# A change to a kernel

A Trainium2 kernel in raw Bass. Each change is traced through the code before it is run; then its result is given, and at the end why.

## The inputs

From the reference program:

~~~python
D_MODEL = 1024
BATCH = 1
SEQ = 512
DEPTH = 1
DEC_BATCH = 8
DEC_SEQ = 4
PAST_LEN = 4096
PAGE_SIZE = 128
D_MIX = D_MODEL
D_POOL = D_MIX // 2
D_CONV = D_MIX - D_POOL
POOL_WINDOWS = (2, 4, 8, 16)
N_POOL_GROUPS = len(POOL_WINDOWS)
POOL_GROUP = D_POOL // N_POOL_GROUPS
POOL_STATE = max(POOL_WINDOWS) - 1
N_CONV_HEADS = 8
CONV_W = 3
CONV_STATE = CONV_W - 1
D_IN = D_POOL + 3 * D_CONV
N_EXPERTS = 32
TOP_K = 4
D_FF = D_MODEL
SWIGLU_LIMIT = 7.0
SWIGLU_ALPHA = 1.702
MOE_BLOCK = 128
EPS = 1e-5
kernel_name = "hybrid_pool_shortconv_moe_adaln_step"
_drawn_inputs = setup_inputs
def setup_inputs(seed: int = 0) -> dict:
    key = jax.random.key(seed)
    ks = jax.random.split(key, 26)
    f32 = jnp.float32
    nrm = lambda k, shape, s: (jax.random.normal(k, shape, f32) * s)
    L = DEPTH
    return {
        "x_prompt": nrm(ks[0], (BATCH, SEQ, D_MODEL), 1.0),
        "x_sample": nrm(ks[1], (DEC_BATCH, DEC_SEQ, D_MODEL), 1.0),
        "state_pool": nrm(ks[2], (L, DEC_BATCH, POOL_STATE, D_POOL), 1.0),
        "state_conv": nrm(ks[3], (L, DEC_BATCH, CONV_STATE, D_CONV), 1.0),
        "c_prompt": nrm(ks[4], (BATCH, D_MODEL), 1.0),
        "c_sample": nrm(ks[5], (DEC_BATCH, D_MODEL), 1.0),
        "norm1": 1.0 + nrm(ks[6], (L, D_MODEL), 0.02),
        "norm2": 1.0 + nrm(ks[7], (L, D_MODEL), 0.02),
        "w_ada": nrm(ks[8], (L, D_MODEL, 6 * D_MODEL), 0.5 * D_MODEL ** -0.5),
        "b_ada": nrm(ks[9], (L, 6 * D_MODEL), 0.02),
        "w_in": nrm(ks[10], (L, D_MODEL, D_IN), D_MODEL ** -0.5),
        "w_pool": nrm(ks[11], (L, N_POOL_GROUPS, POOL_GROUP, POOL_GROUP), POOL_GROUP ** -0.5),
        "pool_scale": 1.0 + nrm(ks[12], (L, D_POOL), 0.1),
        "w_conv": nrm(ks[13], (L, CONV_W, D_CONV), CONV_W ** -0.5),
        "w_out": nrm(ks[14], (L, D_MIX, D_MODEL), D_MIX ** -0.5),
        "w_router": nrm(ks[15], (L, D_MODEL, N_EXPERTS), D_MODEL ** -0.5),
        "b_router": nrm(ks[16], (L, N_EXPERTS), 0.01),
        "w_gate": nrm(ks[17], (L, N_EXPERTS, D_MODEL, D_FF), D_MODEL ** -0.5),
        "b_gate": nrm(ks[18], (L, N_EXPERTS, D_FF), 0.02),
        "w_up": nrm(ks[19], (L, N_EXPERTS, D_MODEL, D_FF), D_MODEL ** -0.5),
        "b_up": nrm(ks[20], (L, N_EXPERTS, D_FF), 0.02),
        "w_down": nrm(ks[21], (L, N_EXPERTS, D_FF, D_MODEL), D_FF ** -0.5),
        "b_down": nrm(ks[22], (L, N_EXPERTS, D_MODEL), 0.02),
        "final_norm": 1.0 + nrm(ks[23], (D_MODEL,), 0.02),
    }
def setup_inputs(seed=0):
    import zlib
    import numpy as np
    out = dict(_drawn_inputs(seed))
    spreads = {}
    factors = {'norm2': 3.49,
     'b_router': 5.018,
     'b_gate': 8.0,
     'b_up': 8.0,
     'b_down': 28.159,
     'final_norm': 8.446}
    for name, (base, spread) in spreads.items():
        noise = np.random.default_rng([zlib.crc32(name.encode()), seed]).standard_normal(out[name].shape)
        drawn = base * np.exp(spread * noise) if base else spread * noise
        out[name] = __import__('jax').numpy.asarray(drawn.astype(out[name].dtype))
    for name, factor in factors.items():
        out[name] = (out[name] * factor).astype(out[name].dtype)
    return out
~~~

## The kernel

This version passes the check below. Parts that the changes do not touch are left out, as marked.

~~~python
from contextlib import ExitStack
import concourse.bass as bass
from concourse import mybir
ALU = mybir.AluOpType
ACT = mybir.ActivationFunctionType
AX = mybir.AxisListType
F32 = mybir.dt.float32
F32R = mybir.dt.float32r
BF16 = mybir.dt.bfloat16
I32 = mybir.dt.int32
U32 = mybir.dt.uint32
P = 128
D = 1024
KT = D // P
SEQ = 512
DEC_B, DEC_T = 8, 4
NS = DEC_B * DEC_T
PT = SEQ // P
TT = PT + 1
NTOK = SEQ + NS
NC = 1 + DEC_B
# ... lines 22 to 26 left out
E = 32
TOPK = 4
LIMIT = 7.0
ALPHA = 1.702
EPS = 1e-5
HALF = 512
CW = 256
ADA_CH = 6 * D // CW
IN_CH = 4 * DP // CW
OUT_CH = D // CW
DENSE_CH = ADA_CH + IN_CH + OUT_CH
# ... lines 38 to 46 stand in the diff
SH1, SC1, G1, SH2, SC2, G2 = range(PARTS)
# ... lines 48 to 54 stand in the diff
                y_prompt, y_sample, new_pool_prompt, new_conv_prompt, new_pool_sample, new_conv_sample):
    h2_dram = nc.dram_tensor("h2_rows", (NTOK, D), F32).ap()
    y_dram = nc.dram_tensor("expert_rows", (ROWS, D), F32).ap()
    top = ExitStack()
    with top:
        def sem(name):
            return top.enter_context(nc.semaphore(name))
        def keep(name, shape, dt=F32):
            return top.enter_context(nc.sbuf_tensor(name, shape, dt))
        psum = [top.enter_context(nc.psum_tensor(f"acc{i}", [P, 2, HALF], F32)) for i in range(4)]
        acc_g, acc_u, acc_y, tp = psum
# ... lines 66 to 72 stand in the diff
        rank_m = keep("rank_m", [P, TT, E + 1])
# ... lines 74 to 86 stand in the diff
        ov_base = keep("ov_base", [P, MAX_OV])
        sel_p = keep("sel_p", [P, Q, P])
# ... lines 89 to 92 left out
        raw_loaded = [sem(f"raw_loaded{s}") for s in range(SLOTS)]
        part = ExitStack()
        def sb(name, shape, dt=F32):
            return part.enter_context(nc.sbuf_tensor(name, shape, dt))
# ... lines 97 to 100 left out
        junk = sb("junk", [P, D])
# ... lines 102 to 113 left out
        g1_bc = sb("g1_bc", [P, D])
        c_rows = g1_bc[0:NC, :]
# ... lines 116 to 122 stand in the diff
        wpool_sb = sb("wpool_sb", [P, GR, P])
        wr_sb = sb("wr_sb", [P, KT, E])
# ... lines 125 to 147 left out
        small = [sb(f"small{i}", [P, E]) for i in range(3)]
# ... lines 149 to 163 left out
        bias_loaded = sem("bias_loaded")
# ... lines 165 to 202 left out
        bias_ready = sem("bias_ready")
# ... lines 204 to 214 left out
        IN_COL = [0, 1, 4, 5, 6, 7, 2, 3]
        at = {key: n for n, key in enumerate(order)}
        assert len(order) == DENSE_CH and DENSE_CH % SLOTS == 0
        def dense_src(kind, k):
            if kind == "out":
                return w_out[0].rearrange("(c k p) n -> c p k n", k=KC, p=P)[k]
            w, col = (w_ada[0], k) if kind == "ada" else (w_in[0], IN_COL[k])
# ... lines 222 to 227 left out
        def expert_src(kind, e, c):
            w = {"g": w_gate, "u": w_up, "d": w_down}[kind]
# ... lines 230 to 236 stand in the diff
        block = part.enter_context(nc.Block())
        @block.sync
        def _(sp):
            sp.dma_start(c_rows[0:1, :], c_prompt).then_inc(c_loaded, 16)
            sp.dma_start(c_rows[1:NC, :], c_sample).then_inc(c_loaded, 16)
            sp.dma_start(x_sb[:, 0:PT, :], x_prompt[0].rearrange("(t p) d -> p t d", p=P)).then_inc(x_loaded, 16)
            sp.dma_start(x_sb[0:NS, PT, :], x_sample.rearrange("b t d -> (b t) d")).then_inc(x_loaded, 16)
            for n, (kind, k) in enumerate(order):
                if n >= SLOTS:
                    sp.wait_ge(*used(n - SLOTS))
                sp.dma_start(chunk_view(n), dense_src(kind, k)).then_inc(raw_loaded[n % SLOTS], 16)
                if n == SLOTS - 1:
                    sp.wait_ge(rows_cleared, 4)
                    for q in range(Q):
                        lo_, hi_ = q * CPAD, q * CPAD + NC
# ... lines 252 to 282 left out
        def _(pool):
            def step(ins):
                step.n += 1
                ins.then_inc(pool_step, 1)
                pool.wait_ge(pool_step, step.n)
# ... lines 288 to 293 left out
            step(pool.affine_select(out=ident[:, :], in_=ident[:, :], compare_op=ALU.not_equal, fill=1.0,
                                    base=0, pattern=[[-1, P]], channel_multiplier=1))
            step(pool.memset(sel_p[:, :, :], 1.0))
            step(pool.affine_select(out=sel_p[:, :, :], in_=sel_p[:, :, :], compare_op=ALU.is_equal, fill=0.0,
                                    base=0, pattern=[[-CPAD, Q], [0, P]], channel_multiplier=1))
            step(pool.memset(sel_s[:, :, :], 1.0))
            for q in range(Q):
                v = sel_s[:, q, :].rearrange("p (s t) -> p s t", t=DEC_T)
                step(pool.affine_select(out=v, in_=v, compare_op=ALU.is_equal, fill=0.0, base=-1 - CPAD * q,
                                        pattern=[[-1, DEC_B], [0, DEC_T]], channel_multiplier=1))
# ... lines 304 to 311 left out
            step(pool.affine_select(out=tri[:, :], in_=tri[:, :], compare_op=ALU.is_gt, fill=0.0,
                                    base=0, pattern=[[1, P]], channel_multiplier=-1))
            step(pool.memset(ones_bf[:, :], 1.0))
            step(pool.memset(ones_e[:, :], 1.0))
            for out_, pat in ((iota_m, P), (iota_e, E), (iota_j, MAX_OV)):
                step(pool.iota(out_[:, :], pattern=[[1, pat]], base=0, channel_multiplier=0,
                               allow_small_or_imprecise_dtypes=True))
            step(pool.iota(p_col[:, :], pattern=[[0, 1]], base=0, channel_multiplier=1,
                           allow_small_or_imprecise_dtypes=True))
            step(pool.iota(tok_bf[:, :, 0], pattern=[[P, TT]], base=0, channel_multiplier=0,
# ... lines 322 to 334 stand in the diff
                    .then_inc(state_stored, 16)
            pool.wait_ge(so_ready, 2)
# ... lines 337 to 344 left out
        def _(act):
# ... lines 346 to 354 left out
            def square(t, done):
                r = norm_rows(t)
                if not (done == 0 and t == 0):
                    act.wait_ge(act_step, done * TT + t)
# ... lines 359 to 363 left out
                square(t, 0)
            act.wait_ge(act_step, TT)
# ... lines 366 to 373 stand in the diff
                      tp[:, :, :].rearrange("p b (k n) -> p (b k) n", n=P)[:, :, 0:r])
            for t in range(TT):
# ... lines 376 to 379 left out
            act.activation(uext_s[:, :, :, 0:PAST], tp[:, 0, 0:GR * n].rearrange("p (g s r) -> p g s r", g=GR, r=PAST),
                           ACT.Copy).then_inc(new_packed, 1)
            n = DEC_B * CPAST
            act.activation(vext_s[:, :, :, 0:CPAST],
                           tp[:, 1, 0:GR * n].rearrange("p (g s r) -> p g s r", g=GR, r=CPAST),
                           ACT.Copy).then_inc(new_packed, 1)
# ... lines 386 to 393 left out
            def leave(f, dst, dst_s):
# ... lines 395 to 397 left out
                act.activation(dst_s, z_sample[f % 2], ACT.Copy).then_inc(z_evac, 1)
            def by_seq(t_):
# ... lines 400 to 406 stand in the diff
                leave(GR + g, gate_c[:, g, 0:SEQ], by_seq(gate_c[:, g, SEQ:NTOK]))
            empty("g1", g1_bc[:, :], whole)
            leave(3 * GR, gate_b[:, 0, 0:SEQ], by_seq(gate_b[:, 0, SEQ:NTOK]))
            leave(3 * GR + 1, gate_b[:, 1, 0:SEQ], by_seq(gate_b[:, 1, SEQ:NTOK]))
# ... lines 411 to 417 stand in the diff
                act.activation(mix_t[:, g, 0:SEQ], pm_p[g], ACT.Identity, scale=par[:, g:g + 1]).then_inc(pm_ready, 1)
            empty("s2", a2_bc[:, 1, :], whole)
# ... lines 420 to 425 left out
            def states(i0):
                for i in (i0, i0 + 1):
                    act.wait_ge(tp_full, TP[f"so{i0 // 2}"] + 1)
                    act.activation(state_o[i], tp[0:state_o[i].shape[0], i % 2, :], ACT.Copy).then_inc(so_ready, 1)
# ... lines 430 to 460 left out
        def _(dve):
            def step(ins):
                step.n += 1
                ins.then_inc(dve_step, 1)
                dve.wait_ge(dve_step, step.n)
# ... lines 466 to 519 left out
            for g, w in enumerate(WINDOWS):
# ... lines 521 to 526 left out
                dve.tensor_tensor(pooled[:, g, 0:w - 1], s[:, PAST:PAST + w - 1], uext[:, g, PAST:PAST + w - 1],
                                  ALU.subtract).then_inc(pooled_ready, 1)
# ... lines 529 to 536 stand in the diff
                dve.wait_ge(z_done, f + 1)
                dve.wait_ge(z_evac, 2 * 2 * GR)
# ... lines 539 to 617 left out
            dve.tensor_tensor(gates[:, :, :], top_v[:, :, 0:TOPK], top_v[:, :, 0:1].to_broadcast([P, TT, TOPK]),
                              ALU.subtract).then_inc(shifted, 1)
# ... lines 620 to 626 left out
            incl, nb, ov_incl = [t_[:, :] for t_ in small]
            step(dve.tensor_tensor_scan(incl, ones_e[:, :], cnt[:, :], 0.0, ALU.mult, ALU.add))
# ... lines 629 to 645 stand in the diff
            step(dve.tensor_tensor(ov_cmp, ov_incl.unsqueeze(1).to_broadcast([P, MAX_OV, E]),
                                   iota_j[:, :].unsqueeze(2).to_broadcast([P, MAX_OV, E]), ALU.is_le))
            step(dve.tensor_reduce(ov_expert[:, :], ov_cmp, AX.X, ALU.add))
            step(dve.tensor_scalar(ov_expert[:, :], ov_expert[:, :], float(E - 1), None, ALU.min))
            step(dve.tensor_copy(ov_expert_i[:, :], ov_expert[:, :]))
# ... lines 651 to 657 stand in the diff
            step(dve.tensor_tensor(gates[:, :, :], gates[:, :, :],
                                   e_sum[:, :].unsqueeze(2).to_broadcast([P, TT, TOPK]), ALU.mult))
        @block.tensor
        def _(pe):
            def chunk(kind, k):
                n = at[(kind, k)]
                pe.wait_ge(raw_loaded[n % SLOTS], 16 * (n // SLOTS + 1))
# ... lines 665 to 674 left out
            def spread(samples, p, dst):
                sel, r = (sel_s, NS) if samples else (sel_p, P)
# ... lines 677 to 831 left out
        NCH = 3 * MCH
        TOTAL = E * NCH
        def pos(i, c):
            if isinstance(i, int) and i == 0:
                return c
            if isinstance(i, int) and i == E:
                return NCH * E - MCH + c - 2 * MCH
# ... lines 839 to 845 stand in the diff
            base = (DENSE_CH + pos(1, c)) // SLOTS + 1
            return (i - 1) * (16 * NCH // SLOTS) + 16 * base
# ... lines 848 to 889 stand in the diff
            y_copied = sem("y_copied")
            rows_filled = sem("rows_filled")
# ... lines 892 to 897 stand in the diff
                def load(i, c):
# ... lines 899 to 905 stand in the diff
                    load(0, c)
                with sp.Fori(1, E) as i:
# ... lines 908 to 912 left out
            def _(pool):
                pool.memset(rows[:, :], 0.0).then_inc(rows_filled, 1)
                pool.wait_ge(rows_filled, 1)
                def gather(e):
                    pool.wait_ge(id_ready, e + 1)
                    if not (isinstance(e, int) and e == 0):
                        pool.wait_ge(row_tp, e)
                    if not isinstance(e, int):
                        pool.nop(nofuse=True)
                    pool.indirect_dma_start(rows[:, :], None, h2_dram,
                                            bass.IndirectOffsetOnAxis(ap=row_id[:, 0:1], axis=0),
                                            bounds_check=NTOK - 1, oob_is_err=False).then_inc(row_gathered, 16)
                def scatter(e):
                    pool.wait_ge(y_copied, e + 1)
# ... lines 927 to 953 stand in the diff
                with pool.Fori(2, E - 1) as i:
                    step(i)
# ... lines 956 to 1167 stand in the diff
                turn_rows(1)
                gate_up(1)
                down(1)
                with pe.Fori(2, E - 1) as i:
                    gate_up(i)
                    down(i)
# ... lines 1174 to 1180 stand in the diff
            def sb(name, shape, dt=F32):
                return extra.enter_context(nc.sbuf_tensor(name, shape, dt))
            rows = sb("ov_rows", [P, D])
            ht = sb("ov_ht", [P, D])
            at_ = sb("ov_at", [P, D])
            g_sb = sb("ov_g", [P, D])
            s_sb = sb("ov_s", [P, D])
            u_sb = sb("ov_u", [P, D])
            y_sb = sb("ov_y", [P, D])
            member = sb("ov_member", [P, TT, P], BF16)
            row_id = sb("ov_row_id", [P, 1], U32)
            y_idx = sb("ov_y_idx", [P, 1], U32)
# ... lines 1193 to 1199 stand in the diff
            ov_id = sem("ov_id")
            ov_gathered = sem("ov_gathered")
# ... lines 1202 to 1260 left out
            def _(dve):
                CHAIN = 7
                def body(j):
                    k = 0
                    def step(ins):
                        nonlocal k
                        k += 1
                        ins.then_inc(ov_chain, 1)
                        dve.wait_ge(ov_chain, CHAIN * j + k)
# ... lines 1270 to 1275 left out
                    step(dve.tensor_scalar(past_end[:, :], cnt[:, bass.ds(e, 1)], row_rank[:, 0:1], float(SKIP),
                                           ALU.is_le, ALU.mult))
# ... lines 1278 to 1284 stand in the diff
                                             in1=past_end[:, :], op0=ALU.add, op1=ALU.add).then_inc(ov_id, 1)
                    dve.wait_ge(ov_mm, NCH * j + MCH)
                    dve.tensor_scalar(g_sb[:, :], g_ps, LIMIT, None, ALU.min).then_inc(ov_g, 1)
                    dve.wait_ge(ov_mm, NCH * j + 2 * MCH)
# ... lines 1289 to 1291 left out
                    dve.scalar_tensor_tensor(out=u_sb[:, :], in0=u_sb[:, :], scalar=1.0, in1=g_sb[:, :],
                                             op0=ALU.add, op1=ALU.mult).then_inc(ov_act, 1)
# ... lines 1294 to 1332 left out
        with ExitStack() as final:
            def sb(name, shape, dt=F32):
                return final.enter_context(nc.sbuf_tensor(name, shape, dt))
# ... lines 1336 to 1381 left out
                def step(ins):
                    step.n += 1
                    ins.then_inc(fin_step, 1)
                    dve.wait_ge(fin_step, step.n)
# ... lines 1386 to 1460 left out
~~~

## The check

Each version is built for the chip and then run in the instruction-level simulator with its race detector on. The run must end, and the outputs must be finite and agree with the reference within bounds. A version can fail by a data race, a semaphore race, a deadlock, NaN or inf, wrong values, a read of memory that it has not written, or a refusal by the build. The simulator fills memory that was never written with NaN and refuses most reads of bytes that still belong to an earlier tile.

## Change 1, to the kernel above

~~~diff
--- before.py
+++ after.py
@@ -38,9 +38,12 @@
 SLOTS = 6
 KC = 2
 MCH = KT // KC
-SPLIT = 4
 SLOT_F = KC * D
-MAX_OV = TOPK * NTOK // P - 1
+TB = 32
+CAP = 3 * TB
+BSPLIT = 3
+ACOL = HALF + CW
+MAX_OV = TOPK * NTOK // (CAP + 1)
 Q = 4
 QW = D // Q
 PARTS = 6
@@ -48,7 +51,7 @@
 CPAD = P // Q
 ROWS = TOPK * NTOK
 SKIP = 1 << 20
-EXTRA = -(-NTOK // P) - 1
+EXTRA = -(-(NTOK - CAP) // P)
 def hybrid_step(nc, x_prompt, x_sample, state_pool, state_conv, c_prompt, c_sample, norm1, norm2,
                 w_ada, b_ada, w_in, w_pool, pool_scale, w_conv, w_out, w_router, b_router,
                 w_gate, b_gate, w_up, b_up, w_down, b_down, final_norm,
@@ -66,7 +69,7 @@
         raw = [keep(f"raw{s}", [P, SLOT_F]) for s in range(SLOTS)]
         x_sb = keep("x_sb", [P, TT, D])
         mod = keep("mod", [P, PARTS * QW])
-        bias_t = [keep(f"bias_{m}", [2 * E, D], F32R) for m in ("gate", "up", "down")]
+        bias_t = [keep(f"bias_{m}", [BSPLIT * E, D], BF16) for m in ("gate", "up", "down")]
         ident = keep("ident", [P, P])
         iota_m = keep("iota_m", [P, P])
         p_col = keep("p_col", [P, 1])
@@ -74,13 +77,14 @@
         cnt = keep("cnt", [P, E])
         start = keep("start", [P, E])
         skip = keep("skip", [P, E + 1])
-        y_row = keep("y_row", [P, E])
+        y_row = keep("y_row", [P, E, 2])
+        place = keep("place", [P, 4])
         slot_f = keep("slot_f", [P, TT, TOPK])
         slot_i = keep("slot_i", [P, TT, TOPK], U32)
         gates = keep("gates", [P, TT, TOPK])
         tok_bf = keep("tok_bf", [P, TT, 2], BF16)
-        expert_id2 = keep("expert_id2", [2 * E, E + 1])
-        pmod = keep("pmod", [2 * E, 1])
+        expert_id3 = keep("expert_id3", [BSPLIT * E, E + 1])
+        pmod = keep("pmod", [BSPLIT * E, 1])
         n_ov_i = keep("n_ov_i", [P, 1], I32)
         ov_expert = keep("ov_expert", [P, MAX_OV])
         ov_expert_i = keep("ov_expert_i", [P, MAX_OV], I32)
@@ -116,7 +120,7 @@
         g1_bc_s = sb("g1_bc_s", [NS, D])
         a2_bc = sb("a2_bc", [P, 2, D])
         a2_bc_s = gate_c[0:NS, :, :].rearrange("p g n -> p (g n)")[:, 0:2 * D].rearrange("p (a n) -> p a n", a=2)
-        b_raw = [a2_bc[0:2 * E, 0, :], a2_bc[0:2 * E, 1, :], junk[0:2 * E, :]]
+        b_raw = [a2_bc[0:BSPLIT * E, 0, :], a2_bc[0:BSPLIT * E, 1, :], junk[0:BSPLIT * E, :]]
         cols = sb("cols", [P, 2, KT // Q, Q, CPAD])
         par = sb("par", [P, 4 * GR])
         par_rows = sb("par_rows", [4 * GR, P])
@@ -230,7 +234,7 @@
             rows = w[0].rearrange("e (c k p) n -> e c p k n", k=KC, p=P)
             return rows[e, c] if isinstance(e, int) else rows[bass.ds(e, 1), c].rearrange("a p k n -> (a p) k n")
         FIRST_STREAM = [("g", 0, c) for c in range(MCH)] + [("u", 0, c) for c in range(MCH)]
-        POOL_STEPS = 21
+        POOL_STEPS = 20 + BSPLIT + 4 * Q
         CONSTS = 21
         def norm_rows(t):
             return P if t < PT else NS
@@ -322,13 +326,18 @@
                            allow_small_or_imprecise_dtypes=True))
             step(pool.iota(tok_bf[:, :, 1], pattern=[[0, TT]], base=0, channel_multiplier=1,
                            allow_small_or_imprecise_dtypes=True))
-            step(pool.iota(expert_id2[:, :], pattern=[[1, E + 1]], base=0,
+            step(pool.iota(expert_id3[:, :], pattern=[[1, E + 1]], base=0,
                            channel_multiplier=0, allow_small_or_imprecise_dtypes=True))
-            for half in range(2):
-                ins = pool.iota(pmod[half * E:(half + 1) * E, :], pattern=[[0, 1]], base=0,
-                                channel_multiplier=1, allow_small_or_imprecise_dtypes=True)
-                if half:
-                    step(ins)
+            for g in range(BSPLIT):
+                step(pool.iota(pmod[g * E:(g + 1) * E, :], pattern=[[0, 1]], base=0,
+                               channel_multiplier=1, allow_small_or_imprecise_dtypes=True))
+            for g in range(Q):
+                lo_, hi_ = g * TB, (g + 1) * TB
+                for col, base in ((0, TB * (g // 2)), (1, 2 * TB)):
+                    step(pool.iota(place[lo_:hi_, col:col + 1], pattern=[[0, 1]], base=base,
+                                   channel_multiplier=1, allow_small_or_imprecise_dtypes=True))
+                step(pool.memset(place[lo_:hi_, 2:3], float(g % 2)))
+                step(pool.memset(place[lo_:hi_, 3:4], float(g)))
             assert step.n == POOL_STEPS, step.n
             for s in range(DEC_B):
                 pool.dma_start(new_pool_sample[0, s, 0:PAST - DEC_T, :], state_pool[0, s, DEC_T:PAST, :])\
@@ -366,8 +375,8 @@
             act.activation(ss[:, :], ss[:, :], ACT.Sqrt, bias=eps_c[:, 0:1], scale=1.0 / D).then_inc(sq_done, 1)
             act.wait_ge(sq_done, 1)
             for m, b in enumerate((b_gate, b_up, b_down)):
-                for half in range(2):
-                    act.dma_start(b_raw[m][half * E:(half + 1) * E, :], b[0]).then_inc(bias_loaded, 16)
+                for g in range(BSPLIT):
+                    act.dma_start(b_raw[m][g * E:(g + 1) * E, :], b[0]).then_inc(bias_loaded, 16)
             def turned(name, t):
                 r = norm_rows(t)
                 empty(name, h_t[:, :, t * P:t * P + r],
@@ -400,7 +409,7 @@
                 return t_.rearrange("p (s t) -> p s t", t=DEC_T)
             for g in range(GR):
                 leave(g, uext[:, g, PAST:PAST + SEQ], uext_s[:, g, :, PAST:PAST + DEC_T])
-            act.wait_ge(bias_loaded, 16 * 6)
+            act.wait_ge(bias_loaded, 16 * 3 * BSPLIT)
             for m in range(3):
                 act.activation(bias_t[m][:, :], b_raw[m], ACT.Copy).then_inc(bias_hi, 1)
             for g in range(GR):
@@ -411,7 +420,7 @@
             empty("g1_s", g1_bc_s[:, :], whole[0:NS, :])
             leave(3 * GR + 2, gate_b[:, 2, 0:SEQ], by_seq(gate_b[:, 2, SEQ:NTOK]))
             leave(3 * GR + 3, gate_b[:, 3, 0:SEQ], by_seq(gate_b[:, 3, SEQ:NTOK]))
-            act.wait_ge(bias_ready, 3)
+            act.wait_ge(bias_ready, 3 * 2)
             empty("a2", a2_bc[:, 0, :], whole)
             for g in range(GR):
                 act.wait_ge(pm_done, g + 1)
@@ -529,8 +538,12 @@
                 dve.wait_ge(pooled_ready, g + 1)
             dve.wait_ge(bias_hi, 3)
             for m in range(3):
-                dve.tensor_tensor(bias_t[m][E:2 * E, :], b_raw[m][E:2 * E, :],
-                                  bias_t[m][E:2 * E, :].bitcast(F32), ALU.subtract).then_inc(bias_ready, 1)
+                second, third = slice(E, 2 * E), slice(2 * E, 3 * E)
+                step(dve.tensor_tensor(b_raw[m], b_raw[m], bias_t[m][:, :], ALU.subtract))
+                dve.tensor_copy(bias_t[m][second, :], b_raw[m][second, :]).then_inc(bias_ready, 1)
+                step(dve.tensor_copy(bias_t[m][third, :], b_raw[m][third, :]))
+                step(dve.tensor_tensor(b_raw[m][third, :], b_raw[m][third, :], bias_t[m][third, :], ALU.subtract))
+                dve.tensor_copy(bias_t[m][third, :], b_raw[m][third, :]).then_inc(bias_ready, 1)
             add_ada(G1)
             for g in range(GR):
                 f = 2 * GR + g
@@ -629,17 +642,22 @@
             step(dve.tensor_tensor(start[:, :], incl, cnt[:, :], ALU.subtract))
             step(dve.tensor_scalar(skip[:, 0:E], cnt[:, :], p_col[:, 0:1], float(SKIP), ALU.is_le, ALU.mult))
             step(dve.memset(skip[:, E:E + 1], float(SKIP)))
-            step(dve.scalar_tensor_tensor(out=y_row[:, :], in0=start[:, :], scalar=p_col[:, 0:1], in1=skip[:, 0:E],
-                                          op0=ALU.add, op1=ALU.add))
+            for i, parts in enumerate((2, Q)):
+                slot, piece = place[:, i:i + 1], place[:, 2 + i:3 + i]
+                past, first_ = small[1], small[2]
+                step(dve.tensor_scalar(past[:, :], cnt[:, :], slot, float(SKIP), ALU.is_le, ALU.mult))
+                step(dve.tensor_scalar(first_[:, :], start[:, :], slot, float(parts), ALU.add, ALU.mult))
+                step(dve.scalar_tensor_tensor(out=y_row[:, :, i], in0=first_[:, :], scalar=piece, in1=past[:, :],
+                                              op0=ALU.add, op1=ALU.add))
             step(dve.tensor_tensor(slot_e[:, :, :], rank_ps, start[:, :].unsqueeze(1).to_broadcast([P, TT, E]),
                                    ALU.add))
             step(dve.tensor_tensor(pick, onehot, slot_e[:, :, :].unsqueeze(2).to_broadcast([P, TT, TOPK, E]),
                                    ALU.mult))
             step(dve.tensor_reduce(slot_f[:, :, :], pick, AX.X, ALU.add))
             step(dve.tensor_copy(slot_i[:, :, :], slot_f[:, :, :]))
-            step(dve.tensor_scalar(nb, cnt[:, :], float(P), None, ALU.is_gt))
-            for k in range(2, EXTRA + 1):
-                step(dve.scalar_tensor_tensor(out=nb, in0=cnt[:, :], scalar=float(k * P), in1=nb,
+            step(dve.tensor_scalar(nb, cnt[:, :], float(CAP), None, ALU.is_gt))
+            for k in range(1, EXTRA):
+                step(dve.scalar_tensor_tensor(out=nb, in0=cnt[:, :], scalar=float(CAP + k * P), in1=nb,
                                               op0=ALU.is_gt, op1=ALU.add))
             step(dve.tensor_tensor_scan(ov_incl, ones_e[:, :], nb, 0.0, ALU.mult, ALU.add))
             step(dve.tensor_copy(n_ov_i[:, :], ov_incl[:, E - 1:E]))
@@ -651,7 +669,7 @@
             step(dve.tensor_tensor(ov_cmp, ov_cmp, nb.unsqueeze(1).to_broadcast([P, MAX_OV, E]), ALU.mult))
             step(dve.tensor_reduce(ov_base[:, :], ov_cmp, AX.X, ALU.add))
             step(dve.tensor_tensor(ov_base[:, :], iota_j[:, :], ov_base[:, :], ALU.subtract))
-            step(dve.tensor_scalar(ov_base[:, :], ov_base[:, :], 1.0, float(P), ALU.add, ALU.mult))
+            step(dve.tensor_scalar(ov_base[:, :], ov_base[:, :], float(P), float(CAP), ALU.mult, ALU.add))
             dve.wait_ge(exp_done, 1)
             step(dve.tensor_reduce(e_sum[:, :], gates[:, :, :], AX.X, ALU.add))
             step(dve.reciprocal(e_sum[:, :], e_sum[:, :]))
@@ -839,7 +857,7 @@
             return i * NCH + (c - MCH)
         def ring(i, c, n):
             return (pos(i, c) if isinstance(i, int) else pos(1, c)) % n
-        assert NCH % SLOTS == 0 and NCH % SPLIT == 0
+        assert NCH % SLOTS == 0
         def loaded_value(i, c):
             if isinstance(i, int):
                 return 16 * ((DENSE_CH + pos(i, c)) // SLOTS + 1)
@@ -848,42 +866,33 @@
         with ExitStack() as experts:
             def sb(name, shape, dt=F32):
                 return experts.enter_context(nc.sbuf_tensor(name, shape, dt))
-            w_hi = [sb(f"w_hi{s}", [P, SLOT_F], F32R) for s in range(SPLIT)]
-            w_lo = [sb(f"w_lo{s}", [P, SLOT_F], F32R) for s in range(SPLIT)]
-            rows = sb("rows", [P, D])
-            ht_hi = sb("ht_hi", [P, KT, P], F32R)
-            ht_lo = sb("ht_lo", [P, KT, P], F32R)
-            at_hi = sb("at_hi", [P, KT, P], F32R)
-            at_lo = sb("at_lo", [P, KT, P], F32R)
-            g_sb = sb("g_sb", [P, D])
-            s_sb = sb("s_sb", [P, D])
-            u_sb = sb("u_sb", [P, D])
-            a_sb = sb("a_sb", [P, D])
-            y_sb = sb("y_sb", [P, D])
-            member = sb("member", [P, TT, P], BF16)
-            row_id = sb("row_id", [P, 1], U32)
-            y_idx = sb("y_idx", [P, 1], U32)
-            sel_gu = sb("sel_gu", [2 * E, P], F32R)
-            sel_d = sb("sel_d", [2 * E, P], F32R)
-            hi_ready = sem("hi_ready")
-            lo_ready = sem("lo_ready")
+            rows = sb("rows", [CAP, D])
+            ht = sb("ht", [P, KT, CAP])
+            at_ = sb("at", [P, ACOL])
+            g_sb = sb("g_sb", [P, ACOL])
+            s_sb = sb("s_sb", [P, ACOL])
+            u_sb = sb("u_sb", [P, ACOL])
+            a_sb = sb("a_sb", [P, ACOL])
+            y_sb = sb("y_sb", [P, ACOL])
+            member = sb("member", [P, TT, CAP], BF16)
+            row_id = sb("row_id", [CAP, 1], U32)
+            y_idx = sb("y_idx", [P, 2], U32)
+            sel_gu = sb("sel_gu", [BSPLIT * E, TB], BF16)
+            sel_d = sb("sel_d", [BSPLIT * E, TB], BF16)
             mm_done = sem("mm_done")
             member_ready = sem("member_ready")
             id_done = sem("id_done")
             id_ready = sem("id_ready")
             row_gathered = sem("row_gathered")
             row_tp = sem("row_tp")
-            ht_hi_ready = sem("ht_hi_ready")
-            ht_lo_ready = sem("ht_lo_ready")
+            ht_ready = sem("ht_ready")
             g_clipped = sem("g_clipped")
             sig_done = sem("sig_done")
+            glu_done = sem("glu_done")
             u_clipped = sem("u_clipped")
-            u_plus = sem("u_plus_one")
-            glu_done = sem("glu_done")
             act_ready = sem("act_ready")
             act_tp = sem("act_tp")
-            at_hi_ready = sem("at_hi_ready")
-            at_lo_ready = sem("at_lo_ready")
+            at_ready = sem("at_ready")
             sel_gu_ready = sem("sel_gu_ready")
             sel_d_ready = sem("sel_d_ready")
             y_idx_ready = sem("y_idx_ready")
@@ -892,6 +901,9 @@
             y_stored = sem("y_stored")
             flat = lambda t: t[:, :, :].rearrange("p b n -> p (b n)")
             tp_flat, g_ps, u_ps, y_ps = flat(tp), flat(acc_g), flat(acc_u), flat(acc_y)
+            id_ps = acc_g[0:CAP, 1, CW:CW + 2]
+            y_main = y_dram.rearrange("r (h n) -> (r h) n", n=HALF)
+            y_last = y_dram.rearrange("r (q n) -> (r q) n", n=CW)
             block2 = experts.enter_context(nc.Block())
             @block2.sync
             def _(sp):
@@ -899,7 +911,7 @@
                     n = pos(i, c)
                     s = ring(i, c, SLOTS)
                     kind = "gud"[c // MCH]
-                    sp.wait_ge(lo_ready, n - (SLOTS - 1))
+                    sp.wait_ge(mm_done, n - (SLOTS - 1))
                     sp.dma_start(raw[s][:, :].rearrange("p (k n) -> p k n", k=KC),
                                  expert_src(kind, i - (kind == "d"), c % MCH)).then_inc(raw_loaded[s], 16)
                 for c in range(SLOTS, 2 * MCH):
@@ -927,27 +939,17 @@
                     pool.wait_ge(y_idx_ready, e + 1)
                     if not isinstance(e, int):
                         pool.nop(nofuse=True)
-                    pool.indirect_dma_start(y_dram, bass.IndirectOffsetOnAxis(ap=y_idx[:, 0:1], axis=0),
-                                            y_sb[:, :], None, bounds_check=ROWS - 1, oob_is_err=False)\
+                    pool.indirect_dma_start(y_main, bass.IndirectOffsetOnAxis(ap=y_idx[:, 0:1], axis=0),
+                                            y_sb[:, 0:HALF], None, bounds_check=2 * ROWS - 1, oob_is_err=False)\
                         .then_inc(y_stored, 16)
-                def gate(e):
-                    pool.wait_ge(sig_done, e + 1)
-                    pool.tensor_tensor(g_sb[:, :], g_sb[:, :], s_sb[:, :], ALU.mult).then_inc(glu_done, 1)
-                    pool.wait_ge(u_clipped, e + 1)
-                    if not isinstance(e, int):
-                        pool.nop(nofuse=True)
-                    pool.tensor_scalar(u_sb[:, :], u_sb[:, :], 1.0, None, ALU.add).then_inc(u_plus, 1)
-                    pool.wait_ge(glu_done, e + 1)
-                    pool.wait_ge(u_plus, e + 1)
-                    if not (isinstance(e, int) and e == 0):
-                        pool.wait_ge(act_tp, e)
-                    pool.tensor_tensor(a_sb[:, :], u_sb[:, :], g_sb[:, :], ALU.mult).then_inc(act_ready, 1)
+                    pool.indirect_dma_start(y_last, bass.IndirectOffsetOnAxis(ap=y_idx[:, 1:2], axis=0),
+                                            y_sb[:, HALF:ACOL], None, bounds_check=Q * ROWS - 1, oob_is_err=False)\
+                        .then_inc(y_stored, 16)
                 def step(i):
                     if not (isinstance(i, int) and i == E - 1):
                         gather(i + 1)
                     if not (isinstance(i, int) and i < 2):
                         scatter(i - 2)
-                    gate(i)
                 gather(0)
                 step(0)
                 step(1)
@@ -956,212 +958,175 @@
                 step(E - 1)
                 scatter(E - 2)
                 scatter(E - 1)
-                pool.wait_ge(y_stored, 16 * E)
+                pool.wait_ge(y_stored, 32 * E)
             @block2.scalar
             def _(act):
-                def hi(i, c):
-                    n = pos(i, c)
-                    act.wait_ge(raw_loaded[ring(i, c, SLOTS)], loaded_value(i, c))
-                    if not isinstance(n, int) or n >= SPLIT:
-                        act.wait_ge(mm_done, n - (SPLIT - 1))
-                    act.activation(w_hi[ring(i, c, SPLIT)][:, :], raw[ring(i, c, SLOTS)][:, :], ACT.Copy)\
-                        .then_inc(hi_ready, 1)
                 def y_out(e):
                     act.wait_ge(mm_done, pos(e + 2, 0) if not (isinstance(e, int) and e >= E - 2) else
                                 NCH * (e + 2) - MCH if e == E - 2 else TOTAL)
                     if not (isinstance(e, int) and e == 0):
-                        act.wait_ge(y_stored, 16 * e)
-                    act.activation(y_sb[:, :], y_ps, ACT.Copy).then_inc(y_copied, 1)
-                    col = y_row[:, e:e + 1] if isinstance(e, int) else y_row[:, bass.ds(e, 1)]
-                    act.activation(y_idx[:, :], col, ACT.Copy).then_inc(y_idx_ready, 1)
-                def turn_hi(e):
+                        act.wait_ge(y_stored, 32 * e)
+                    act.activation(y_sb[:, :], y_ps[:, 0:ACOL], ACT.Copy).then_inc(y_copied, 1)
+                    cols_ = y_row[:, e:e + 1, :] if isinstance(e, int) else y_row[:, bass.ds(e, 1), :]
+                    act.activation(y_idx[:, :], cols_.rearrange("p e i -> p (e i)"), ACT.Copy)\
+                        .then_inc(y_idx_ready, 1)
+                def turned_rows(e):
                     act.wait_ge(row_tp, e + 1)
-                    act.activation(flat(ht_hi), tp_flat, ACT.Copy).then_inc(ht_hi_ready, 1)
-                def act_hi(e):
+                    act.activation(ht[:, :, :].rearrange("p (b k) n -> p b (k n)", b=2), tp[:, :, 0:KT // 2 * CAP],
+                                   ACT.Copy).then_inc(ht_ready, 1)
+                def turned_act(e):
                     act.wait_ge(act_tp, e + 1)
-                    act.activation(flat(at_hi), tp_flat, ACT.Copy).then_inc(at_hi_ready, 1)
+                    act.activation(at_[:, :], tp_flat[:, 0:ACOL], ACT.Copy).then_inc(at_ready, 1)
                 def sigmoid(e):
                     act.wait_ge(g_clipped, e + 1)
                     act.activation(s_sb[:, :], g_sb[:, :], ACT.Sigmoid, scale=ALPHA).then_inc(sig_done, 1)
-                def step(i, last=False):
-                    first = isinstance(i, int) and i == 0
-                    hi(i, 3)
+                def step(i):
                     if not (isinstance(i, int) and i < 2):
                         y_out(i - 2)
-                    for c in range(4, 8):
-                        hi(i, c)
-                    if not first:
-                        act_hi(i - 1)
+                    if not (isinstance(i, int) and i == 0):
+                        turned_act(i - 1)
                     sigmoid(i)
-                    if not first:
-                        for c in range(8, NCH):
-                            hi(i, c)
-                    lead = 2 * MCH if last else 0
-                    hi(i + 1, lead)
-                    hi(i + 1, lead + 1)
-                    if not last:
-                        turn_hi(i + 1)
-                    hi(i + 1, lead + 2)
-                for c in range(3):
-                    hi(0, c)
-                turn_hi(0)
+                    if not (isinstance(i, int) and i == E - 1):
+                        turned_rows(i + 1)
+                turned_rows(0)
                 step(0)
                 step(1)
-                step(2)
-                with act.Fori(3, E - 1) as i:
+                with act.Fori(2, E - 1) as i:
                     step(i)
-                step(E - 1, last=True)
-                hi(E, NCH - 1)
+                step(E - 1)
                 y_out(E - 2)
-                act_hi(E - 1)
+                turned_act(E - 1)
                 y_out(E - 1)
             @block2.vector
             def _(dve):
-                def lo(i, c):
-                    dve.wait_ge(hi_ready, pos(i, c) + 1)
-                    s = ring(i, c, SPLIT)
-                    dve.tensor_tensor(w_lo[s][:, :], raw[ring(i, c, SLOTS)][:, :], w_hi[s][:, :].bitcast(F32),
-                                      ALU.subtract).then_inc(lo_ready, 1)
                 def members(e):
                     if not (isinstance(e, int) and e == 0):
                         dve.wait_ge(id_done, e)
                     col = rank_m[:, :, e:e + 1] if isinstance(e, int) else rank_m[:, :, bass.ds(e, 1)]
-                    dve.tensor_tensor(member[:, :, :], iota_m[:, :].unsqueeze(1).to_broadcast([P, TT, P]),
-                                      col.to_broadcast([P, TT, P]), ALU.is_equal).then_inc(member_ready, 1)
+                    dve.tensor_tensor(member[:, :, :], iota_m[:, 0:CAP].unsqueeze(1).to_broadcast([P, TT, CAP]),
+                                      col.to_broadcast([P, TT, CAP]), ALU.is_equal).then_inc(member_ready, 1)
                 def ids(e):
                     dve.wait_ge(id_done, e + 1)
                     if not (isinstance(e, int) and e == 0):
                         dve.wait_ge(row_gathered, 16 * e)
-                    col = skip[:, e:e + 1] if isinstance(e, int) else skip[:, bass.ds(e, 1)]
-                    dve.scalar_tensor_tensor(out=row_id[:, :], in0=y_ps[:, 0:1], scalar=y_ps[:, 1:2], in1=col,
+                    col = skip[0:CAP, e:e + 1] if isinstance(e, int) else skip[0:CAP, bass.ds(e, 1)]
+                    dve.scalar_tensor_tensor(out=row_id[:, :], in0=id_ps[:, 0:1], scalar=id_ps[:, 1:2], in1=col,
                                              op0=ALU.add, op1=ALU.add).then_inc(id_ready, 1)
                 def select(out_, e, done):
-                    col = expert_id2[:, e:e + 1] if isinstance(e, int) else expert_id2[:, bass.ds(e, 1)]
-                    dve.tensor_scalar(out_[:, :], col.to_broadcast([2 * E, P]), pmod[:, 0:1], None, ALU.is_equal)\
-                        .then_inc(done, 1)
-                def turn_lo(e):
-                    dve.wait_ge(ht_hi_ready, e + 1)
-                    dve.tensor_tensor(flat(ht_lo), tp_flat, flat(ht_hi).bitcast(F32), ALU.subtract)\
-                        .then_inc(ht_lo_ready, 1)
-                def act_lo(e):
-                    dve.wait_ge(at_hi_ready, e + 1)
-                    dve.tensor_tensor(flat(at_lo), tp_flat, flat(at_hi).bitcast(F32), ALU.subtract)\
-                        .then_inc(at_lo_ready, 1)
-                    select(sel_d, e, sel_d_ready)
+                    col = expert_id3[:, e:e + 1] if isinstance(e, int) else expert_id3[:, bass.ds(e, 1)]
+                    dve.tensor_scalar(out_[:, :], col.to_broadcast([BSPLIT * E, TB]), pmod[:, 0:1], None,
+                                      ALU.is_equal).then_inc(done, 1)
                 def step(i, last=False):
                     first = isinstance(i, int) and i == 0
-                    lo(i, 3)
                     if not last:
                         members(i + 2)
-                    for c in range(4, 7):
-                        lo(i, c)
-                    dve.wait_ge(mm_done, pos(i, 3) + 1)
+                    dve.wait_ge(mm_done, pos(i, MCH - 1) + 1)
                     if not first:
                         dve.wait_ge(act_ready, i)
-                    dve.tensor_scalar(g_sb[:, :], g_ps, LIMIT, None, ALU.min).then_inc(g_clipped, 1)
-                    lo(i, 7)
+                    dve.tensor_scalar(g_sb[:, :], g_ps[:, 0:ACOL], LIMIT, None, ALU.min).then_inc(g_clipped, 1)
                     if not first:
-                        act_lo(i - 1)
+                        select(sel_d, i - 1, sel_d_ready)
                     if not last:
                         ids(i + 2)
+                    dve.wait_ge(sig_done, i + 1)
+                    dve.tensor_tensor(g_sb[:, :], g_sb[:, :], s_sb[:, :], ALU.mult).then_inc(glu_done, 1)
+                    dve.wait_ge(mm_done, pos(i, 2 * MCH - 1) + 1)
+                    dve.tensor_scalar(u_sb[:, :], u_ps[:, 0:ACOL], LIMIT, -LIMIT, ALU.min, ALU.max)\
+                        .then_inc(u_clipped, 1)
+                    dve.wait_ge(u_clipped, i + 1)
+                    dve.wait_ge(glu_done, i + 1)
                     if not first:
-                        lo(i, 8)
-                        lo(i, 9)
-                        lo(i, 10)
-                    dve.wait_ge(mm_done, pos(i, 7) + 1)
-                    dve.tensor_scalar(u_sb[:, :], u_ps, LIMIT, -LIMIT, ALU.min, ALU.max).then_inc(u_clipped, 1)
-                    if not first:
-                        lo(i, 11)
+                        dve.wait_ge(act_tp, i)
+                    dve.scalar_tensor_tensor(out=a_sb[:, :], in0=u_sb[:, :], scalar=1.0, in1=g_sb[:, :],
+                                             op0=ALU.add, op1=ALU.mult).then_inc(act_ready, 1)
                     if not last:
                         select(sel_gu, i + 1, sel_gu_ready)
-                    lead = 2 * MCH if last else 0
-                    lo(i + 1, lead)
-                    lo(i + 1, lead + 1)
-                    if not last:
-                        turn_lo(i + 1)
-                    lo(i + 1, lead + 2)
                 members(0)
                 ids(0)
                 members(1)
-                for c in range(3):
-                    lo(0, c)
                 select(sel_gu, 0, sel_gu_ready)
                 ids(1)
-                turn_lo(0)
                 step(0)
                 with dve.Fori(1, E - 1) as i:
                     step(i)
                 step(E - 1, last=True)
-                act_lo(E - 1)
-                lo(E, NCH - 1)
+                dve.wait_ge(mm_done, NCH * E - MCH)
+                select(sel_d, E - 1, sel_d_ready)
             @block2.tensor
             def _(pe):
                 def row_ids(e):
                     pe.wait_ge(member_ready, e + 1)
+                    if not (isinstance(e, int) and e == 0):
+                        pe.wait_ge(id_ready, e)
                     for t in range(TT):
-                        mm = pe.matmul(y_ps[:, 0:2], member[:, t, :], tok_bf[:, t, :], start=(t == 0),
-                                       stop=(t == TT - 1))
+                        mm = pe.matmul(id_ps, member[:, t, :], tok_bf[:, t, :], start=(t == 0), stop=(t == TT - 1))
                     mm.then_inc(id_done, 1)
-                def turn(src_, done):
-                    for k in range(KT):
-                        mm = pe.transpose(tp_flat[:, k * P:(k + 1) * P], src_[:, k * P:(k + 1) * P], ident[:, :])
-                    mm.then_inc(done, 1)
                 def turn_rows(e):
                     pe.wait_ge(row_gathered, 16 * (e + 1))
-                    turn(rows, row_tp)
+                    for k in range(KT):
+                        mm = pe.transpose(tp[:, k // 4, (k % 4) * CAP:(k % 4 + 1) * CAP], rows[:, k * P:(k + 1) * P],
+                                          ident[0:CAP, 0:CAP])
+                    mm.then_inc(row_tp, 1)
+                def turn_act():
+                    for k in range(ACOL // P):
+                        mm = pe.transpose(tp_flat[:, k * P:(k + 1) * P], a_sb[:, k * P:(k + 1) * P], ident[:, :])
+                    mm.then_inc(act_tp, 1)
+                def part(out_, n):
+                    p = (n % Q) * TB
+                    return out_[p:p + TB, 0:HALF] if n < Q else out_[p:p + TB, HALF:ACOL]
+                def feats(w, n):
+                    return w[..., (n % 2) * HALF:(n % 2 + 1) * HALF] if n < Q else w[..., (n - Q) * CW:(n - Q + 1) * CW]
                 def bias(out_, sel, table):
-                    for h in range(2):
-                        pe.matmul(out_[:, h * HALF:(h + 1) * HALF], sel[:, :], table[:, h * HALF:(h + 1) * HALF],
-                                  start=True, stop=False)
-                def product(i, c, x_hi, x_lo, out_):
-                    pe.wait_ge(lo_ready, pos(i, c) + 1)
-                    s = ring(i, c, SPLIT)
-                    wh = w_hi[s][:, :].rearrange("p (k h n) -> p k h n", k=KC, h=2)
-                    wl = w_lo[s][:, :].rearrange("p (k h n) -> p k h n", k=KC, h=2)
+                    for n in range(2 * Q):
+                        pe.matmul(part(out_, n), sel[:, :], feats(table[:, :], n), start=True, stop=False)
+                def product(i, c, x_of, out_):
+                    pe.wait_ge(raw_loaded[ring(i, c, SLOTS)], loaded_value(i, c))
+                    w = raw[ring(i, c, SLOTS)][:, :].rearrange("p (k n) -> p k n", k=KC)
                     for kk in range(KC):
                         k = (c % MCH) * KC + kk
-                        for x, w in ((x_hi, wh), (x_hi, wl), (x_lo, wh)):
-                            for h in range(2):
-                                mm = pe.matmul(out_[:, h * HALF:(h + 1) * HALF], x[:, k, :], w[:, kk, h, :],
-                                               start=False, stop=(k == KT - 1 and x is x_lo))
+                        for n in range(2 * Q):
+                            mm = pe.matmul(part(out_, n), x_of(k, n), feats(w[:, kk, :], n), start=False,
+                                           stop=(k == KT - 1))
                     mm.then_inc(mm_done, 1)
+                def row_slots(k, n):
+                    b = n // 2 if n < Q else 2
+                    return ht[:, k, b * TB:(b + 1) * TB]
+                def act_slots(k, n):
+                    if n < Q:
+                        col = (k % 4) * P + (n // 2) * 2 * TB + (k // 4) * TB
+                    else:
+                        col = HALF + (k % 2) * P + (k // 2) * TB
+                    return at_[:, col:col + TB]
                 def gate_up(i, last=False):
                     first = isinstance(i, int) and i == 0
-                    pe.wait_ge(ht_lo_ready, i + 1)
+                    pe.wait_ge(ht_ready, i + 1)
                     pe.wait_ge(sel_gu_ready, i + 1)
                     if not first:
                         pe.wait_ge(g_clipped, i)
                     bias(g_ps, sel_gu, bias_t[0])
                     for c in range(0, MCH):
-                        product(i, c, ht_hi, ht_lo, g_ps)
+                        product(i, c, row_slots, g_ps)
                     if not first:
                         pe.wait_ge(act_ready, i)
-                        turn(a_sb, act_tp)
+                        turn_act()
                     if not last:
-                        if isinstance(i, int) and i < 2:
-                            pe.wait_ge(id_ready, i + 2)
-                        else:
-                            pe.wait_ge(y_copied, i - 1)
                         row_ids(i + 2)
                     if not first:
                         pe.wait_ge(u_clipped, i)
                     bias(u_ps, sel_gu, bias_t[1])
                     for c in range(MCH, 2 * MCH):
-                        product(i, c, ht_hi, ht_lo, u_ps)
+                        product(i, c, row_slots, u_ps)
                 def down(i, rows_follow=True):
-                    pe.wait_ge(at_lo_ready, i)
+                    pe.wait_ge(at_ready, i)
                     pe.wait_ge(sel_d_ready, i)
-                    if rows_follow:
-                        pe.wait_ge(id_ready, i + 3)
-                    else:
+                    if not (isinstance(i, int) and i == 1):
                         pe.wait_ge(y_copied, i - 1)
                     bias(y_ps, sel_d, bias_t[2])
                     for c in range(2 * MCH, NCH):
-                        product(i, c, at_hi, at_lo, y_ps)
+                        product(i, c, act_slots, y_ps)
                         if c == 2 * MCH + 1 and rows_follow:
                             turn_rows(i + 1)
                 row_ids(0)
-                pe.wait_ge(id_ready, 1)
                 row_ids(1)
                 turn_rows(0)
                 gate_up(0)
@@ -1174,7 +1139,7 @@
                 gate_up(E - 1, last=True)
                 down(E - 1, rows_follow=False)
                 pe.wait_ge(act_ready, E)
-                turn(a_sb, act_tp)
+                turn_act()
                 down(E, rows_follow=False)
         LOADS = (DENSE_CH + TOTAL) // SLOTS
         with ExitStack() as extra:
@@ -1193,7 +1158,7 @@
             rel = sb("ov_rel", [P, TT, 1])
             row_rank = sb("ov_row_rank", [P, 1])
             past_end = sb("ov_past_end", [P, 1])
-            sel = sb("ov_sel", [2 * E, P], F32R)
+            sel = sb("ov_sel", [BSPLIT * E, P], BF16)
             ov_chain = sem("ov_chain")
             ov_member = sem("ov_member_ready")
             ov_id_mm = sem("ov_id_mm")
@@ -1278,7 +1243,7 @@
                     step(dve.scalar_tensor_tensor(out=y_idx[:, :], in0=start[:, bass.ds(e, 1)],
                                                   scalar=row_rank[:, 0:1], in1=past_end[:, :],
                                                   op0=ALU.add, op1=ALU.add))
-                    dve.tensor_scalar(sel[:, :], ov_expert[0:2 * E, bass.ds(j, 1)].to_broadcast([2 * E, P]),
+                    dve.tensor_scalar(sel[:, :], ov_expert[0:BSPLIT * E, bass.ds(j, 1)].to_broadcast([BSPLIT * E, P]),
                                       pmod[:, 0:1], None, ALU.is_equal).then_inc(ov_member, 1)
                     dve.wait_ge(ov_id_mm, j + 1)
                     dve.scalar_tensor_tensor(out=row_id[:, :], in0=y_ps[:, 0:1], scalar=y_ps[:, 1:2],
~~~

### Trace

**Step 1, the diff in order.**
- Constants: TB=32, CAP=96, BSPLIT=3, ACOL=768, MAX_OV=2176//97=22, EXTRA=ceil(448/128)=4.
- `bias_t` becomes [96, 1024] BF16. `y_row` is [P,32,2], and `place`, `expert_id3` and `pmod` are new or resized. `b_raw` takes 96 partitions.
- Pool: `POOL_STEPS`, three `pmod` iotas and 16 `place` steps.
- ACT: nine bias DMAs, with waits `16 * 3 * BSPLIT` and `bias_ready` 6.
- DVE: three-way bias split, two-column `y_row`, new overflow thresholds and `ov_base`.
- Expert block: the hi/lo buffers and their semaphores go. `raw` feeds PE directly. `id_ps` moves to bank 1 of `acc_g`. Outputs are cut into 32-partition quadrants and there are two scatters per expert. The GLU moves from Pool to DVE.
- PE: new `part`, `feats`, slot functions and waits. Overflow: `sel` has 96 rows.

**Step 2, Pool counts.** The old 21 steps held one for `pmod`, leaving 20. Now 20+3+4*4=39, equal to `20 + BSPLIT + 4 * Q`, so the assert holds. Each `place` slice starts at 0, 32, 64 or 96. Does DVE wait for all 39 before it reads `place`? The waits on `POOL_STEPS` and `CONSTS` lie in omitted lines, so this stays unassessed.

**Step 3, bias split.** ACT rounds all 96 rows to BF16. DVE forms the residual r1 in `b_raw`. Rows 32:64 take bf16(r1). Rows 64:96 take bf16(r1), then r2 is formed and bf16(r2) stored. Three terms sum to the bias. The dependent operations use `step`, and two increments times three tables give the awaited 6. DMA count: 3*3*16=144, which matches.

**Step 4, routing.** Quadrants 0 to 3 get main slots 0..31, 0..31, 32..63, 32..63 with pieces 0,1,0,1, giving row (start+slot)*2+piece. The last column gives (start+64+p)*4+g. An absent slot adds 1<<20, beyond 4352 and 8704 rows. `past` is `small[1]` and `first_` is `small[2]`; both are dead before `nb` and `ov_incl` are rewritten. Overflow thresholds are 96, 224, 352, 480, and the fourth block ends at 608, above 544. `ov_base` becomes 128*index+96, as needed. The backing of `ov_cmp` for 22*32 elements is in omitted lines.

**Step 5, layouts.** Row transposes put four 96-column results in each `tp` bank, 384 of 512 columns; ACT copies exactly `0:KT // 2 * CAP`. Activations: quadrant g, column f holds feature (g%2)*512+f. For k=5, slot block 1, `act_slots` gives 1*128+64+32=224, which is quadrant 3 of block 1, feature 640. The tail with k=5 gives 512+128+64, which is quadrant 2, feature 640. Both agree with `feats`.

**Step 6, accumulation.** `part` places n=0..3 in bank 0, quadrants 0..3, and n=4..7 in bank 1. Could one `start=True` clear another group's bits? The Trainium skill's PSUM page puts the clearing at bank × quadrant, and all eight pieces differ in that pair. Mixed BF16 then fp32 contributions both land as fp32.

**Step 7, weight ring.** `load` waits `mm_done >= n-5`, so product n-6 has finished with the same slot. Positions are 0..7 for i=0, 8..19 for i=1, and 380..383 at the end. PE consumes in that order and waits on `raw_loaded`. Nothing overtakes here.

**Step 8, removed waits and progress.** At i=2, PE waits `act_ready` 2 from DVE step 1, transposes, and gives `act_tp` 2. DVE step 2 needs that only before writing `a_sb`. `row_ids(4)` waits `member_ready` 5 and `id_ready` 4, the latter from step 1. `down(2)` waits `at_ready` 2, `sel_d_ready` 2 and `y_copied` 1. ACT `y_out(0)` needs `mm_done` 20, already supplied by `down(1)`. Pool `gather(3)` precedes `scatter(0)`. At the end `y_out(30)` waits 380 and `y_out(31)` waits 384. No cycle appears.

**Step 9, shared SBUF.** `s_sb` is rewritten by ACT only after `g_clipped`, which DVE issues after waiting on its own `act_ready`. `ht` is rewritten after `row_tp`, and those transposes follow the products that read it. In the loop `tp` alternates: `turn_act` follows the `ht_ready` wait, and `turn_rows` follows the `at_ready` wait. `y_sb` and `y_idx` wait for `32 * e`, both scatters complete.

**Step 10, the new home of `id_ps`.** `id_ps = acc_g[0:CAP, 1, CW:CW + 2]` occupies columns 256..257 of bank 1, quadrants 0 to 2. The clip reads `g_ps[:, 0:ACOL]`, thus columns 0..255 of the same bank. Does anything hold `row_ids(i + 2)` back until that read ends?
- For i=0, PE finishes the fourth gate product, so `mm_done` is 4. DVE's `dve.wait_ge(mm_done, pos(i, MCH - 1) + 1)` passes and the clip starts.
- PE skips `turn_act` and enters `row_ids(2)`: `member_ready` 3 came from `members(2)`, ahead of the clip, and `id_ready` 2 came from `ids(1)`, before step 0.
- PE awaits `g_clipped` 1 only at `gate_up(1)`.

So PE writes bank 1 while DVE may read it, with disjoint bytes but the same bank × quadrant. For a middle i=10, `turn_act` waits `act_ready` 10 from DVE step 9, and `id_ready` 12 also comes from step 9. The transposes only delay PE; they order nothing. The last iteration has no `row_ids`.

**Step 11, the opening.** DVE issues `select(sel_gu, 0, ...)` before `ids(1)`. Before its gate bias PE's `gate_up(0)` waits `ht_ready` 1 and `sel_gu_ready` 1, but not `id_ready` 2. Its gate bias writes acc_g bank 1 while `ids(1)` may still be reading `id_ps` there. This is a second unordered pair in that bank. In later iterations `sel_gu_ready` i+2 is issued after `ids(i + 2)`, which removes this one.

**Step 12, weighing.** The skill's PSUM page says that a TensorE write and a VectorE read in one bank × quadrant collide even at disjoint columns, and asks for guarding by bank. Both findings fit that case; step 11's pair is met first, while step 10's pair recurs at 31 experts. Bytes never overlap, so values would probably survive a check that works only by byte. The unseen ordering of `place` is a lesser doubt. The forecast is a race report over bank 1 of `acc_g`.

Verdict before the run: it fails with a data race (chance of passing: 30 in 100).

### Result

The version failed with a data race.

~~~text
PsumBankConflict: PSUM bank conflict (core 0): PE WRITE(acc0) and the earlier DVE READ(acc0) both use PSUM bank 1, partitions 0-31, and nothing orders them: the earlier instruction is DVE instruction #212 and engine PE is only synchronized with DVE instructions through #211.
Prior Instruction I-2071 : DVE TensorScalarPtr wait:S[row_gathered]>=16 out=[dt.uint32@row_id_set:[[1, 96], [1, 1]]] in=[dt.float32@acc0_set+768:[[1024, 96], [1, 1]], dt.float32@acc0_set+769:[[1024, 96], [1, 1]], dt.float32@skip_set+1:[[33, 96], [1, 1]]] op0=AluOpType.add reverse0=False op1=AluOpType.add reverse1=False apply_transpose=False is_tensor_scalar_addr=False is_scalar_tensor_tensor=True is_tensor_tensor_scan=False negate_second_output=False  update:S[id_ready]++1
Current Instruction I-2184 :  PE Matmult out=[dt.float32@acc0_set+512:[[1024, 32], [1, 256]]] in=[dt.bfloat16@bias_gate_set:[[1024, 96], [1, 256]], dt.bfloat16@sel_gu_set:[[32, 96], [1, 32]]] start_tensor_calc=True stop_tensor_calc=False tile_size=(128, 32) tile_position=(0, 0) 
~~~

## Trying a fix

Step 11 found this fault: `I-2071`, DVE #212, is `ids(1)` reading acc0 at 768; `I-2184` is the first gate bias piece in bank 1. PE knows DVE only through #211, `select(sel_gu, 0, ...)`. Step 10's pair, `row_ids(i + 2)` against the clip, needs a `g_clipped` wait too.

~~~diff
--- before.py
+++ after.py
@@ -1045,6 +1045,6 @@
                 ids(0)
                 members(1)
+                ids(1)
                 select(sel_gu, 0, sel_gu_ready)
-                ids(1)
                 step(0)
                 with dve.Fori(1, E - 1) as i:
@@ -1111,4 +1111,5 @@
                         turn_act()
                     if not last:
+                        pe.wait_ge(g_clipped, i + 1)
                         row_ids(i + 2)
                     if not first:
~~~

`sel_gu_ready` 1 now follows `ids(1)`, as it does in later iterations, and each id matmul waits for the clip before it. The clip needs only the gate products, `members(i + 2)` and earlier activations, so no cycle appears. No semaphore count changes. The risk is a later fault hidden so far: the loops, the scatters with two index columns, or the overflow block with its partly omitted lines. Chance of passing: 77 in 100.

The patched version passed the check.

The pass bears out the pair reported from step 11; no run tested either hunk alone, so step 10's wait is unproven, and no chip ran the patched version. By the code each hunk orders its own pair; the second also holds PE's following up products behind the clip, since PE runs in program order. `pe.wait_ge(id_ready, 2)` before `gate_up(0)` would replace the swap. "The clip needs only" is false: step 0's clip also follows `ids(1)`, with its waits on `id_done` 2 and `row_gathered` 16; still no cycle.

## Why change 1 failed

The deciding rule, in the message and on the Trainium skill's PSUM page, is that two engines may not share a bank × quadrant unordered, even at disjoint columns. It covers step 10's pair too. In the kernel before the change the ids lay in `y_ps`, the gate bias wrote another tensor, and `row_ids(2)` waited `id_ready` 2. By that page a chip is exposed: an overlap in time raises `PSUM_COLLISION` and mostly corrupts the read. Whether this pair overlaps on a chip is not run.

The trace in hindsight. The forecast was right, and step 11 decided it. Step 10's pair is a real second fault by the code, for i = 0..30, 31 times; the report stopped before it, so it was not run alone. The patched version orders it with the `g_clipped` wait. Step 2 left the ordering of `place`, and step 4 the backing of `ov_cmp`, to omitted lines; the patched version passes with both unchanged, which settles them for the simulator.

To carry over. When a small PSUM result moves into another accumulator's bank, list every other engine's access to that bank × quadrant, the first iteration's included, and find the wait that orders each. Disjoint columns do not order two accesses, and a semaphore raised by an instruction before the read does not order what follows its wait after that read.
